# Transformer layer with gated feed-forward and sparse plus dilated attention

A Trainium2 kernel in Tile, and a series of changes to it. Each change is traced through the code, then its result is given.

The kernel runs normalised feed-forward and attention stages over 512 tokens of width 1024, holding most fp32 matmul operands as a high and a low part and forming most of their products with three matmuls in `mm3`. In `ffn`, the loop over 22 tiles of 128 hidden features computes the gate and up projections into PSUM banks, applies `AF.Silu` on ScalarE and multiplies on VectorE. The down projection is a two-by-two block product in seven multiplications: token halves and even or odd feature tiles split the activations, feature parity and column halves split the weights. `ffn` forms the activation sums `x`, `ev` and `y` and stores four weight sums per tile pair in `tdram`; `ffn_down` multiplies them and combines the results in banks `a`, `b`, `c`, `d` and tiles `u2`, `c22`. Tiles share slots by tag, and the framework derives the waits between DMA queues and engines from the tile accesses.

## The inputs

The reference program's inputs, by name, type and shape:

~~~text
x: float32 [1, 512, 1024]
ffn1_pre: float32 [1, 1024]
ffn1_post: float32 [1, 1024]
ffn1_w_gate: float32 [1, 1024, 2816]
ffn1_w_up: float32 [1, 1024, 2816]
ffn1_w_down: float32 [1, 2816, 1024]
mix_pre: float32 [1, 1024]
mix_post: float32 [1, 1024]
w_in: float32 [1, 1024, 5656]
nsa_pe_k: float32 [1, 32, 64]
nsa_w_ck1: float32 [1, 2048, 256]
nsa_w_ck2: float32 [1, 256, 64]
nsa_pe_v: float32 [1, 32, 64]
nsa_w_cv1: float32 [1, 2048, 256]
nsa_w_cv2: float32 [1, 256, 64]
w_nsa_o: float32 [1, 512, 1024]
w_dil_o: float32 [1, 256, 1024]
w_mix_out: float32 [1, 1024, 1024]
ffn2_pre: float32 [1, 1024]
ffn2_post: float32 [1, 1024]
ffn2_w_gate: float32 [1, 1024, 2816]
ffn2_w_up: float32 [1, 1024, 2816]
ffn2_w_down: float32 [1, 2816, 1024]
~~~

## The kernel

This version passes the check below. Parts that the changes do not touch are left out, as marked.

~~~python
from contextlib import ExitStack
import concourse.bass as bass
import concourse.tile as tile
from concourse import mybir
from concourse.masks import make_identity
F32 = mybir.dt.float32
F32R = mybir.dt.float32r
BF16 = mybir.dt.bfloat16
I32 = mybir.dt.int32
AF = mybir.ActivationFunctionType
OP = mybir.AluOpType
AX = mybir.AxisListType
PSUM = bass.MemoryType.PSUM
P = 128
D = 1024
S = 512
KT = D // P
NT = S // P
DFF = 2816
NF = DFF // P
MIX_TAIL = 8
BUSY = 4, 2, 8, 4, 4
GATES_AHEAD = 4
LAG = 2
EPS = 1e-6
NCMP = 31
FILL = 1e36
FLOOR = 1e32
C_Q, C_KC, C_VC, C_KS, C_VS, C_KW, C_VW, C_G = 0, 512, 640, 768, 896, 1024, 1152, 1280
C_QD, C_KD, C_VD, C_GA = 1304, 2072, 2840, 3608
SLOTS = dict(x=8, Q=4, KA=4, KB=4, V=4, CP=4, W=2, SP=11, PT=8, of=2, ring=3, CB=1)
ACT_TAGS = dict(E=["Q"] * 4 + ["KA"] * 4 + ["KB"] * 4 + ["x"] * 8 + ["of"] * 2, X=["SP"] * 11,
                O=["PT"] * 8 + ["W"] * 2 + ["CB"], Y=["CP"] * 4 + ["V"] * 2)
SPLIT_TAGS = dict(X=["Q"] * 4 + ["KA"] * 2, O=["V"] * 2 + ["KA"] * 2 + ["KB"] * 4 + ["SP"] * 11 + ["PT"] * 3,
                  Y=["PT"] * 5 + ["W"] * 2 + ["CB"] + ["Q"] * 4)
HOLD_TAGS = ["W"] * 2 + ["Q"] * 4 + ["KA"] * 2 + ["V"] * 2 + ["CB", "ring"]
PS_BUFS = dict(S=3, T=2, V=1, F=2)
PS_TAGS = [t for t in PS_BUFS for _ in range(PS_BUFS[t])]
AFTER_FFN, AFTER_MIX = ("SS", "FF", "SS", "TT"), ("SS", "TT", "FF", "SV")
class Layer:
    def __init__(self, ctx, tc, a):
        self.tc, self.nc, self.a = tc, tc.nc, a
        self.pool = ctx.enter_context(tc.tile_pool(name="sb", bufs=1))
        self.psum = ctx.enter_context(tc.tile_pool(name="ps", bufs=1, space=PSUM))
        self.nps = 0
        self.consts()
    def slot(self, tag, dt=F32, shape=(P, S)):
        return self.pool.tile(list(shape), dt, name=tag + "_s", tag=tag, bufs=SLOTS[tag])
    def sbt(self, tag, shape, dt=F32, bufs=1):
        return self.pool.tile(list(shape), dt, name=tag + "_t", tag=tag, bufs=bufs)
    def bank(self, tag=None):
        if tag is None:
            tag = PS_TAGS[self.nps % 8]
            self.nps += 1
        return self.psum.tile([P, S], F32, name="pb_" + tag, tag="p" + tag, bufs=PS_BUFS[tag])
    def consts(self):
        nc, a = self.nc, self.a
        self.ident = self.sbt("ident", [P, P])
        make_identity(nc, self.ident)
        self.mhalf = self.sbt("mhalf", [P, 1])
        nc.vector.memset(self.mhalf, -0.5)
    def raw(self, src, shape):
        r = self.pool.tile([P] + list(shape), F32, name="raw", tag="raw", bufs=3)
        self.nc.sync.dma_start(r, src)
        return r
    def wpair(self, shape):
        n = 1
        for s in shape:
            n *= s
        out = []
        for tag in ("whi", "wlo"):
            w = self.pool.tile([P, 1024], F32R, name=tag, tag=tag, bufs=3)[:, :n]
            if len(shape) == 2:
                w = w.rearrange("p (a b) -> p a b", b=shape[1])
            out.append(w)
        return out
    def split(self, dsthi, dstlo, src):
        self.last_cast = self.nc.scalar.copy(dsthi, src).ins
        self.nc.vector.tensor_sub(dstlo, src, dsthi.bitcast(F32))
    def wslots(self, src, tag):
        out = [], []
        for h in range(2):
            w = [self.slot(tag, F32R).rearrange("p (k f) -> p k f", k=4) for _ in range(2)]
            self.split(w[0], w[1], src[:, 4 * h:4 * h + 4])
            for o, v in zip(out, w):
                o.extend(v[:, k] for k in range(4))
        return out
    def ktiles(self, w):
        return [[v[:, k] for k in range(KT)] for v in w]
    def wsplit(self, src, shape):
        hi, lo = self.wpair(shape)
        self.split(hi, lo, src)
        return hi, lo
    def mm3(self, out, lhi, llo, rhi, rlo, start, stop, skip=False):
        mm = self.nc.tensor.matmul
        mm(out, lhi, rhi, start=start, stop=False, skip_group_check=skip)
        mm(out, lhi, rlo, start=False, stop=False, skip_group_check=skip)
        mm(out, llo, rhi, start=False, stop=stop, skip_group_check=skip)
    def meansq(self, src, n, f=1.0, junk=None):
        if junk is None:
            junk = self.sbt("junk", [P, S], BF16)
        s = self.sbt("ss", [P, 1], bufs=8)
        self.nc.scalar.activation(junk[:, :n], src, AF.Square, scale=f * D ** -0.5, accum_out=s)
        return s
    def rstd(self, parts, f=1.0):
        nc = self.nc
        eps = f * f * EPS
        v = self.sbt("rs", [P, 1], bufs=4)
        if len(parts) == 2:
            nc.vector.tensor_scalar(v, parts[0], parts[1], eps, op0=OP.add, op1=OP.add)
        else:
            nc.vector.tensor_scalar(v, parts[0], eps, None, op0=OP.add)
        r = self.sbt("rs2", [P, 1], bufs=4)
        nc.gpsimd.tensor_tensor(out=r, in0=v, in1=self.mhalf, op=OP.pow)
        return r
    def gains(self, vecs):
        out = []
        for v in vecs:
            gs = [self.slot("CP") for _ in range(2)] if v is not None else None
            for h in range(2 if gs else 0):
                self.nc.sync.dma_start(gs[h], v[h * S:(h + 1) * S].partition_broadcast(P))
            out.append(gs)
        return out
    def row_spread(self, v, tags):
        nc = self.nc
        ones = self.sbt("ones", [1, P])
        nc.vector.memset(ones, 1.0)
        out = []
        for h in range(2):
            row = self.slot("SP")[0:1]
            nc.scalar.dma_start(row, v[h * S:(h + 1) * S].unsqueeze(0))
            b = self.bank(tags[h])
            nc.tensor.matmul(b, ones, row, start=True, stop=True)
            out.append(b)
        return out
    def new_xT(self):
        self.xht = self.sbt("xh", [P, KT, S], F32R)
        self.xlt = self.sbt("xl", [P, KT, S], F32R)
        self.xh = [self.xht[:, k] for k in range(KT)]
        self.xl = [self.xlt[:, k] for k in range(KT)]
    def squares(self, t):
        return [self.meansq(x, S) for x in self.x[2 * t:2 * t + 2]]
    def norm_steps(self, t, pre, tags):
        nc = self.nc
        xn = self.sbt("tmp", [P, D], bufs=2)
        c = slice(t * P, (t + 1) * P)
        xh, xl = self.xht, self.xlt
        pt = {}
        def scale(h, r):
            hc = slice(h * S, (h + 1) * S)
            nc.vector.scalar_tensor_tensor(xn[:, hc], self.x[2 * t + h], r, pre[h], op0=OP.mult, op1=OP.mult)
        def transpose(h):
            pt[h] = self.bank(tags[h])
            for j in range(4):
                nc.tensor.transpose(pt[h][:, j * P:(j + 1) * P], xn[:, (4 * h + j) * P:(4 * h + j + 1) * P], self.ident)
        def cast(h):
            self.last_cast = nc.scalar.copy(xh[:, 4 * h:4 * h + 4, c], pt[h].rearrange("p (j c) -> p j c", j=4)).ins
        def rest(h):
            ks = slice(4 * h, 4 * h + 4)
            nc.vector.tensor_sub(xl[:, ks, c], pt[h].rearrange("p (j c) -> p j c", j=4), xh[:, ks, c].bitcast(F32))
        return scale, transpose, cast, rest
    def norm_T(self, t, pre, tags, sq=None):
        r = self.rstd(sq or self.squares(t))
        scale, transpose, cast, rest = self.norm_steps(t, pre, tags)
        for h in range(2):
            scale(h, r)
        def transposes():
            for h in range(2):
                transpose(h)
                cast(h)
                rest(h)
        return transposes
    def down(self, acts, wload, nk, tail, tags, post, finish):
        nc = self.nc
        gain = None
        self.pending = []
        ms0, y0 = [], []
        for d in range(2):
            banks = [self.bank(tag) for tag in ("STFV", "STFS")[d]]
            held = []
            def mm(t, k, w):
                c = slice(t * P, (t + 1) * P)
                hi, lo = acts[k]
                self.mm3(banks[t], hi[:, c], lo[:, c], w[0], w[1], k == 0, k == nk - 1)
            for k0 in range(0, nk, 2):
                src = wload(d, k0)
                if d == 1 and k0 >= nk - tail:
                    for j in range(2):
                        w = [self.slot(tags.pop(0), F32R) for _ in range(2)]
                        self.split(w[0], w[1], src[:, j])
                        held.append((k0 + j, w))
                else:
                    hi, lo = self.wsplit(src, [2, S])
                    for j in range(2):
                        for t in range(NT):
                            mm(t, k0 + j, (hi[:, j], lo[:, j]))
            if d == 0:
                gain = post()
                for t in range(NT):
                    ms0.append(self.meansq(banks[t], S))
                    nc.vector.tensor_mul(banks[t], banks[t], gain[0][0])
                    y0.append(banks[t])
                continue
            for t in range(NT):
                for k, w in held:
                    mm(t, k, w)
                if t in (1, 2) and self.pending:
                    self.pending.pop(0)()
                r = self.rstd([ms0[t], self.meansq(banks[t], S)])
                y1 = self.slot("ring")
                nc.vector.tensor_mul(y1, banks[t], gain[0][1])
                for x, y in ((self.x[2 * t], y0[t]), (self.x[2 * t + 1], y1)):
                    nc.vector.scalar_tensor_tensor(x, y, r, x, op0=OP.mult, op1=OP.add)
                finish(t, gain[1])
    def ffn(self, wg, wu, wd, post, finish, xsrc, aside=None):
        nc = self.nc
        raws = {}
        first = {}
        self.later = []
        def unit(n, f, slots=False):
            w = {"g": wg, "u": wu}[n]
            if self.pre_split:
                return self.pre_split.pop(0)
            if f % 2 == 0:
                raws[n] = self.raw(w[:, f * P:(f + 2) * P].rearrange("(k p) f -> p k f", p=P), [KT, 2 * P])
            src = raws[n][:, :, (f % 2) * P:(f % 2 + 1) * P]
            if slots:
                return self.wslots(src, "SP")
            return self.ktiles(self.wsplit(src, [KT, P]))
        def mms(w, b, lo, hi):
            c = slice(lo, hi)
            for k in range(KT):
                self.mm3(b[:, c], w[0][k], w[1][k], self.xh[k][:, c], self.xl[k][:, c], k == 0, k == KT - 1)
        def weight_sums(p):
            b = wd[2 * p * P:(2 * p + 2) * P].rearrange("(e p) (h d) -> p e h d", p=P, h=2)
            r = self.sbt("tmp", [P, 2, S], bufs=2)
            add = lambda dst, src: nc.gpsimd.dma_start(dst, src, accum_op=OP.add)
            nc.sync.dma_start(r, b[:, :, 1])
            add(r[:, 1], b[:, 0, 1])
            add(r[:, 0], b[:, 0, 0])
            nc.sync.dma_start(self.tdram[p][:, 2:4], r)
            self.later.append((p, b, r))
            if len(self.later) > 1:
                sums_end()
        def sums_end():
            p, b, r = self.later.pop(0)
            add = lambda dst, src: nc.gpsimd.dma_start(dst, src, accum_op=OP.add)
            add(r[:, 0], b[:, 1, 1])
            nc.sync.dma_start(self.tdram[p][:, 0], r[:, 0])
            add(r[:, 0], b[:, 1, 0])
            nc.sync.dma_start(self.tdram[p][:, 1], r[:, 0])
        todo = [(n, f) for f in range(NF) for n in "gu"]
        for tag, (n, f) in zip("TTFS", todo):
            w = unit(n, f, len(first) == 3)
            b = self.bank(tag)
            first[n, f] = w, b
            mms(w, b, 0, 2 * P)
            if len(first) in (2, 3) and self.pending:
                self.pending.pop(0)()
        self.nps = 7
        tags = {n: list(v) for n, v in ACT_TAGS.items()}
        E, O, X, Y = [], [], [], []
        for f in range(NF):
            p, odd = divmod(f, 2)
            if f == 2 and aside:
                aside()
            bs = []
            for n in "gu":
                if (n, f) in first:
                    w, b = first[n, f]
                    mms(w, b, 2 * P, S)
                else:
                    w = unit(n, f)
                    b = self.bank()
                    mms(w, b, 0, S)
                bs.append(b)
            act = self.slot(tags["O"].pop(0)) if odd else self.slot("ring")
            nc.scalar.activation(act, bs[0], AF.Silu)
            nc.vector.tensor_mul(act, act, bs[1])
            if not odd:
                ev = act
                weight_sums(p)
                if p == NF // 2 - 1:
                    sums_end()
                continue
            O.append(act)
            x = self.slot(tags["X"].pop(0))
            if p % 2 == 0:
                y = self.slot(tags["Y"].pop(0))
                Y.append(y)
            h = slice(0, 256), slice(256, 512)
            nc.vector.tensor_sub(x[:, h[0]], ev[:, h[1]], act[:, h[1]])
            nc.vector.tensor_sub(x[:, h[1]], ev[:, h[0]], ev[:, h[1]])
            nc.vector.tensor_sub(ev[:, h[1]], x[:, h[0]], ev[:, h[0]])
            nc.vector.tensor_add(y[:, h[p % 2]], act[:, h[0]], ev[:, h[1]])
            X.append(x)
            hi, lo = [self.slot(tags["E"].pop(0), F32R) for _ in range(2)]
            self.split(hi, lo, ev)
            E.append((hi, lo))
        self.ffn_down(E, O, X, Y, wd, post, finish, xsrc)
    def ffn_down(self, E, O, X, Y, wd, post, finish, xsrc):
        nc = self.nc
        NP = NF // 2
        tags = {n: list(v) for n, v in SPLIT_TAGS.items()}
        wdv = wd.rearrange("(a e p) d -> e p a d", e=2, p=P)
        weights = {"B11": lambda a, n: wdv[0][:, a:a + n, 0:S], "B21": lambda a, n: wdv[1][:, a:a + n, 0:S],
                   "B22": lambda a, n: wdv[1][:, a:a + n, S:D]}
        for i, nm in enumerate(("T2", "T4", "T1", "T3")):
            weights[nm] = lambda a, n, i=i: self.tdram[a:a + n, :, i].rearrange("a p d -> p a d")
        xh = self.sbt("xh", [P, KT, S], F32R)
        xl = self.sbt("xl", [P, KT, S], F32R)
        parts = {"X": [], "O": [], "Y": []}
        def split_next(nm):
            src = {"X": X, "O": O, "Y": Y}[nm]
            i = len(parts[nm])
            if i == len(src):
                return
            if nm == "X" and i < KT:
                hi, lo = xh[:, i], xl[:, i]
            else:
                hi, lo = [self.slot(tags[nm].pop(0), F32R) for _ in range(2)]
            c = slice(0, 256) if nm == "Y" and i == len(src) - 1 else slice(0, S)
            self.split(hi[:, c], lo[:, c], src[i][:, c])
            parts[nm].append((hi, lo))
        def product(a, wname, banks, start, stop, side=None, tail=0, keep=None, between=None):
            held = []
            def mm(t, k, w):
                hi, lo = a(k, t)
                self.mm3(banks[t], hi, lo, w[0], w[1], start and k == 0, stop and k == NP - 1, True)
            for k0 in range(0, NP, 4):
                n = min(4, NP - k0)
                r = self.raw(weights[wname](k0, n), [n, S])
                for k1 in range(0, n, 2):
                    m = min(2, n - k1)
                    if keep and k0 + k1 + m > NP - tail:
                        for j in range(m):
                            w = [self.slot(keep.pop(0), F32R) for _ in range(2)]
                            self.split(w[0], w[1], r[:, k1 + j])
                            held.append((k0 + k1 + j, w))
                        continue
                    hi, lo = self.wsplit(r[:, k1:k1 + m], [m, S])
                    for j in range(m):
                        k = k0 + k1 + j
                        if k >= NP - tail:
                            held.append((k, (hi[:, j], lo[:, j])))
                        else:
                            for t in range(2):
                                mm(t, k, (hi[:, j], lo[:, j]))
                        if side:
                            side(k)
            for t in range(2):
                for k, w in held:
                    mm(t, k, w)
                if t == 0 and between:
                    between()
        def half(lst, off):
            return lambda k, t: [v[:, off + t * P:off + (t + 1) * P] for v in lst[k]]
        def quarter(k, t):
            o = (k % 2) * 256 + t * P
            return [v[:, o:o + P] for v in parts["Y"][k // 2]]
        a = [self.bank("F") for _ in range(2)]
        product(half(E, 0), "B11", a, True, False, lambda k: k % 2 == 0 and split_next("X"))
        u2 = [self.slot("ring") for _ in range(2)]
        for t in range(2):
            nc.scalar.copy(u2[t], a[t])
        b = [self.bank("S") for _ in range(2)]
        product(half(E, 256), "T2", b, True, True, lambda k: split_next("X"))
        for t in range(2):
            nc.vector.tensor_add(u2[t], b[t], u2[t])
        c = [self.bank("T") for _ in range(2)]
        product(half(parts["X"], 256), "T3", c, True, False, lambda k: k % 2 == 0 and split_next("O"))
        c22 = [self.slot("of") for _ in range(2)]
        for t in range(2):
            nc.vector.tensor_add(c[t], c[t], u2[t])
            nc.scalar.copy(c22[t], c[t])
        d = [self.bank("S"), self.bank("V")]
        product(half(parts["X"], 0), "T1", d, True, False, lambda k: split_next("O"))
        for t in range(2):
            nc.vector.tensor_sub(c22[t], d[t], c22[t])
            nc.vector.tensor_sub(d[t], d[t], u2[t])
        self.load_x(xsrc)
        gain = post()
        product(half(parts["O"], 0), "B21", a, False, True, lambda k: split_next("Y"))
        self.pending = []
        ms = {}
        def scaled(t, h, y):
            ms[t, h] = self.meansq(y, S, 2.0)
            nc.vector.tensor_mul(y, y, gain[0][h])
        def update(t, ys, r=None):
            if r is None:
                r = self.rstd([ms[t, 0], ms[t, 1]], 2.0)
            for h in range(2):
                x = self.x[2 * t + h]
                nc.vector.scalar_tensor_tensor(x, ys[h], r, x, op0=OP.mult, op1=OP.add)
        for t in range(2):
            scaled(t, 0, a[t])
        for t in range(2):
            scaled(2 + t, 1, c22[t])
        product(quarter, "B22", d, False, True, None, 4, None, lambda: scaled(0, 1, d[0]))
        scaled(1, 1, d[1])
        for t in range(2):
            update(t, (a[t], d[t]))
        for t in range(2):
            finish(t, gain[1])
        def between():
            scaled(2, 0, c[0])
            while self.pending:
                self.pending.pop(0)()
        product(half(parts["O"], 256), "T4", c, False, True, None, 6, list(HOLD_TAGS), between)
        update(2, (c[0], c22[0]))
        finish(2, gain[1])
        r = self.rstd([self.meansq(c[1], S, 2.0), ms[3, 1]], 2.0)
        nc.vector.tensor_mul(c[1], c[1], gain[0][0])
        update(3, (c[1], c22[1]), r)
        finish(3, gain[1])
    def wcols(self, segs):
        w = self.a["w_in"][0]
        n = sum(s[1] for s in segs)
        r = self.pool.tile([P, KT, n], F32, name="raw", tag="raw", bufs=3)
        o = 0
        for c, m in segs:
            self.nc.sync.dma_start(r[:, :, o:o + m], w[:, c:c + m].rearrange("(k p) f -> p k f", p=P))
            o += m
        return r
    def proj_T(self, src, bank=None, part=None, w=None):
        if w is None:
            w = [[v[:, k] for k in range(KT)] for v in self.wsplit(src, [KT, P])]
        if bank is None:
            bank = self.bank("F")
        c = slice(*(part or (0, S)))
        for k in range(KT):
            self.mm3(bank[:, c], w[0][k], w[1][k], self.xh[k][:, c], self.xl[k][:, c], k == 0, k == KT - 1)
        return bank, w
    def k_parts(self, b, perm):
        nc = self.nc
        kz = [self.slot("KB", F32R) for _ in range(2)]
        for half in range(2):
            nc.gpsimd.memset(kz[half][64 - 64 * half:128 - 64 * half].bitcast(F32), 0.0)
        k0, k1 = self.slot("KA", F32R), self.slot("KA", F32R)
        nc.scalar.copy(kz[0][0:64], perm(b[0:64]))
# ... lines 441 to 446 left out
    def q_parts(self, b, perm):
        nc = self.nc
        q0, q1 = self.slot("Q", F32R), self.slot("Q", F32R)
        nc.scalar.mul(q0[0:64], perm(b[0:64]), 0.125)
        nc.scalar.mul(q1[64:128], perm(b[64:128]), 0.125)
        nc.vector.scalar_tensor_tensor(q0[64:128], perm(b[0:64]), 0.125, q0[0:64].bitcast(F32), op0=OP.mult, op1=OP.subtract)
        nc.vector.scalar_tensor_tensor(q1[0:64], perm(b[64:128]), 0.125, q1[64:128].bitcast(F32), op0=OP.mult, op1=OP.subtract)
        return q0, q1
    def scores(self, out, q, ka, kb, half, qc, kc):
        mm = self.nc.tensor.matmul
        mm(out, q[:, qc], ka[:, kc], start=True, stop=False)
        mm(out, q[:, qc], kb[half][:, kc], start=False, stop=True)
    def softmax_rows(self, p, s, w, st_m, st_d):
        nc = self.nc
        nc.vector.tensor_tensor_reduce(p, s, w, -1.0, FLOOR, OP.add, OP.min, st_m)
        nc.scalar.activation(p, p, AF.Exp, bias=st_m, scale=-1.0, accum_out=st_d)
    def distances(self):
        nc = self.nc
        di = self.slot("SP", I32)
        nc.gpsimd.iota(di, pattern=[[-1, S]], base=S - P, channel_multiplier=1)
        self.dm = self.sbt("dm", [P, S])
        nc.vector.tensor_copy(self.dm, di)
        nc.gpsimd.affine_select(out=self.dm, in_=self.dm, pattern=[[-1, S]], base=S - P, channel_multiplier=1,
                                compare_op=OP.is_ge, fill=FILL)
        ci = self.slot("SP", I32)[:, :P].rearrange("p (t c) -> p t c", c=32)
        nc.gpsimd.iota(ci, pattern=[[P, NT], [-16, 32]], base=-31, channel_multiplier=1)
        self.cd = self.sbt("cd", [P, NT, 32])
        nc.vector.tensor_copy(self.cd, ci)
        nc.gpsimd.affine_select(out=self.cd, in_=self.cd, pattern=[[P, NT], [-16, 32]], base=-31, channel_multiplier=1,
                                compare_op=OP.is_ge, fill=FILL)
    def positions(self):
        nc = self.nc
        pe = self.slot("SP")
        nc.sync.dma_start(pe[0:16, 0:P], self.a["nsa_pe_k"][0].rearrange("(j r) d -> j (r d)", r=2))
        nc.sync.dma_start(pe[16:32, 0:P], self.a["nsa_pe_v"][0].rearrange("(j r) d -> j (r d)", r=2))
        b = self.bank("T")
        nc.tensor.transpose(b[:, 0:32], pe[0:32, 0:P], self.ident[0:32, 0:32])
        self.pe = self.sbt("pe", [P, 2, 16])
        nc.vector.tensor_copy(self.pe, b[:, 0:32].rearrange("p (a j) -> p a j", a=2))
    def block_rows(self, b):
        nc = self.nc
        kc = [self.slot("SP") for _ in range(2)]
        for g in range(2):
            rows = b[64 * g:64 * g + 64]
            nc.scalar.copy(kc[g][0:64], rows)
            nc.vector.tensor_copy(kc[g][64:128, 0:S - 1], rows[:, 1:S])
        return kc
    def blocks(self, which, kc):
        nc = self.nc
        gf = self.sbt("tmp", [P, 16, 2, NCMP], bufs=2)
        for g in range(2):
            kv = kc[g].rearrange("p (b s) -> p s b", s=16)
# ... lines 499 to 503 left out
        for u in range(4):
            t = self.slot("PT", F32R).rearrange("p (j a m) -> p j a m", j=4, a=2)
            nc.gpsimd.memset(t[:, :, :, m:64].bitcast(F32), 0.0)
            self.split(t[:, :, 0, 0:m], t[:, :, 1, 0:m], gf[:, 4 * u:4 * u + 4].rearrange("p j g b -> p j (g b)"))
            out.append(t.rearrange("p j a m -> p j (a m)"))
        return out
    def w_cmp(self, which):
        return self.a["nsa_w_ck1" if which == 0 else "nsa_w_cv1"][0].rearrange("(j p) n -> p j n", p=P)
    def hidden_early(self, which):
        r = self.raw(self.w_cmp(which)[:, 0:8], [8, 256])
        out = []
        for i in range(0, 8, 2):
            hi, lo = [self.slot("x", F32R).rearrange("p (j n) -> p j n", j=2) for _ in range(2)]
            self.split(hi, lo, r[:, i:i + 2])
            out.extend((hi[:, j], lo[:, j]) for j in range(2))
        return out
    def hidden(self, which, gs, early):
# ... lines 521 to 523 left out
        out = self.hid[:, 256 * which:256 * which + 256]
        r = self.raw(w1[:, 8:16], [8, 256])
        for u in range(4):
            if u < 2:
# ... lines 528 to 534 left out
    def gelu(self):
        nc = self.nc
        m = 2 * NCMP
        x, u1 = self.slot("SP")[0:m], self.slot("SP")[0:m]
        nc.scalar.copy(x, self.hid[64:64 + m])
        nc.vector.tensor_add(x, self.hid[0:m], x)
        nc.scalar.activation(u1, x, AF.Square)
        nc.vector.tensor_scalar(u1, u1, 0.044715, 1.0, op0=OP.mult, op1=OP.add)
        nc.vector.tensor_mul(u1, u1, x)
        nc.scalar.activation(u1, u1, AF.Tanh, scale=0.7978845608028654)
        nc.vector.scalar_tensor_tensor(u1, u1, 1.0, x, op0=OP.add, op1=OP.mult)
        return u1
    def compressed(self, u1):
# ... lines 548 to 551 left out
        for v in hs:
            nc.gpsimd.memset(v.bitcast(F32), 0.0)
        for c in range(4):
            nc.tensor.transpose(tb[:, c * m:(c + 1) * m], u1[:, c * P:(c + 1) * P], self.ident[0:m, 0:m])
# ... lines 556 to 559 left out
        wh, wl = self.wpair([4, P])
        for which, w2 in enumerate((self.a["nsa_w_ck2"][0], self.a["nsa_w_cv2"][0])):
            r2 = self.sbt("w2", [P, 2, 64], bufs=2)
            nc.sync.dma_start(r2, w2.rearrange("(k p) n -> p k n", p=P))
            for i in range(2 - which):
                c = slice(2 * which, 2 * which + 2), slice(64 * i, 64 * i + 64)
# ... lines 566 to 576 left out
        self.vcs = [self.sbt(f"vcs{half}", [P, 2 * 64], F32R) for half in range(2)]
        for half, v in enumerate(self.vcs):
            nc.gpsimd.memset(v.bitcast(F32), 0.0)
            rows = slice(32 * half, 32 * half + 32)
            self.split(v[rows, 0:64], v[rows, 64:128], o[rows])
            far = slice(64 + 32 * half, 96 + 32 * half)
            nc.scalar.copy(v[far], v[rows].bitcast(F32))
    def v_weights(self, n=280):
        nc = self.nc
        ws = []
        w = self.a["w_in"][0].rearrange("(k p) f -> p k f", p=P)
        for k0, nk in ((0, 3), (3, 3), (6, 2)):
            r = self.pool.tile([P, nk, n], F32, name="raw", tag="raw", bufs=3)
            o = 0
            for c, m in ((C_VS, P), (C_VW, P), (C_G, 24)):
                nc.sync.dma_start(r[:, :, o:o + m], w[:, k0:k0 + nk, c:c + m])
                o += m
            ws.append(self.wsplit(r, [nk, n]))
        return ws
    def v_nsa(self, ws, n=280):
# ... lines 597 to 599 left out
        for t in range(NT):
# ... lines 601 to 610 left out
            nc.scalar.activation(self.gate[:, t], b[:, 256:280], AF.Exp, scale=-1.0)
        nc.vector.tensor_scalar(self.gate, self.gate, 1.0, None, op0=OP.add)
        nc.vector.reciprocal(self.gate, self.gate)
    def gated(self, d, n, g):
        nc = self.nc
        nc.vector.tensor_scalar(d, d, 1e-30, None, op0=OP.max)
        nc.vector.reciprocal(d, d)
        nc.vector.tensor_mul(d, d, g)
    def cmp_pair(self, i, q):
# ... lines 620 to 631 left out
        nc.vector.tensor_add(p, sc[:, :, 1], p)
        m = self.sbt("cm", [P, 8], bufs=2)
        d = self.sbt("cden", [P, 8], bufs=2)
        nc.vector.tensor_reduce(m, p, axis=AX.X, op=OP.max)
        nc.vector.tensor_scalar(m, m, -FLOOR, None, op0=OP.max)
        nc.vector.tensor_sub(p, p, m.unsqueeze(2).to_broadcast([P, 8, 32]))
        nc.scalar.activation(p, p, AF.Exp)
        nc.vector.tensor_reduce(d, p, axis=AX.X, op=OP.add)
        g = self.gate.rearrange("p t (h n) -> p t h n", n=3)[:, :, i:i + 5:4, 0]
        self.gated(d.rearrange("p (t h) -> p t h", h=2), 8, g)
# ... lines 642 to 649 left out
    PLACE = {3: (0, 0), 2: (1, 0), 0: (1, 384), 1: (2, 0)}
    TPLACE = {0: (0, 0), 1: (1, 0), 3: (1, 384), 2: (2, 0)}
    def hb_scores(self, q, ka, kb, half, w):
        st = self.sbt("st", [P, 2, NT], bufs=4)
        pt = [self.slot("SP") for _ in range(3)]
        for n, ts in ((0, (3,)), (1, (2, 0)), (2, (1,))):
# ... lines 656 to 665 left out
    def hb_probs(self, st, pt, gate):
        nc = self.nc
        self.gated(st[:, 1], NT, gate)
        for t in (3, 2, 0, 1):
# ... lines 670 to 673 left out
            else:
                nc.gpsimd.tensor_scalar(pp, pp, st[:, 1, t:t + 1], None, op0=OP.mult)
        out = {}
        for kbs in ((0,), (1, 3), (2,)):
# ... lines 678 to 693 left out
    def hb_values(self, probs, br, half, out, first):
        for kk in range(NT):
            v = self.vn[kk][:, 2 * br + half].rearrange("p h d -> p (h d)")
            for pi, pp in enumerate(probs[kk]):
                self.nc.tensor.matmul(out[:, kk * P:S], v, pp, start=first and kk == 0 and pi == 0, stop=False,
                                      skip_group_check=True)
    def fold(self, dst, half, top, bot):
        nc = self.nc
        rows = slice(64 * half, 64 * half + 64)
        far, near = (bot, top) if half == 0 else (top, bot)
        nc.scalar.copy(dst[rows], far)
        nc.vector.tensor_add(dst[rows], near, dst[rows])
    def nsa(self, fillers):
        nc = self.nc
        ident = lambda v: v
        r = self.wcols([(C_KC, 256)])
        src = [r[:, :, 0:P], r[:, :, P:2 * P]]
# ... lines 711 to 713 left out
        for s, tag in zip(src + src2, "FFSV"):
            w = self.wslots(s, "SP") if tag == "V" else None
            early.append(self.proj_T(s, self.bank(tag), (0, 2 * P), w))
            if len(early) in (2, 3):
                self.pending.pop(0)()
        for n, (b, w) in enumerate(early):
            self.proj_T(None, b, (2 * P, S), w)
        rows = [self.block_rows(b) for b, _ in early[:2]]
# ... lines 722 to 732 left out
        probs = {}
        for n in range(len(heads) + LAG):
            if n < len(heads) and n % 4 == 0:
                i = n // 4
                b, _ = self.proj_T(self.wcols([(i * 64, 64), (256 + i * 64, 64)]))
# ... lines 738 to 741 left out
            if m >= 0:
                i, half, br = heads[m]
                probs[m] = self.hb_probs(*live.pop(m), self.gate[:, :, (i + 4 * half) * 3 + 1 + br])
            if n < len(heads):
                i, half, br = heads[n]
                h = i + 4 * half
# ... lines 748 to 752 left out
            if m >= 0:
                i, half, br = heads[m]
                if br == 0:
                    out = self.bank("V")
                    if half == 0:
                        of = self.slot("of")
                self.hb_values(probs.pop(m), br, half, out, br == 0)
                if br == 1:
                    nc.tensor.matmul(out, self.vcs[half], cmps[i], start=False, stop=True, skip_group_check=True)
# ... lines 762 to 777 left out
    def merge_unit(self, u):
        if u % 2 == 0:
            self.mraw = self.wcols([(C_GA + u * P, 2 * P)])
        b, _ = self.proj_T(self.mraw[:, :, (u % 2) * P:(u % 2 + 1) * P])
        s = self.slot("ring")
        self.nc.scalar.copy(s, b)
        self.nc.sync.dma_start(self.gdram[u], s)
    def dil(self, fillers):
        nc = self.nc
        perms = [lambda v: v] + [lambda v: v.rearrange("p (n r) -> p r n", r=4)] * 2
        slopes = [2.0 ** (-8.0 * (n + 1) / 12) for n in range(12)]
        base = self.slot("of")
        base0, base2 = base[:, 0:256], base[:, 256:256 + P]
        nc.gpsimd.affine_select(out=base0, in_=self.dm[:, 256:512], pattern=[[1, 256]], base=0, channel_multiplier=-1,
                                compare_op=OP.is_ge, fill=FILL)
        r4 = self.slot("W", I32)
        nc.gpsimd.iota(r4[:, 0:P], pattern=[[-1, P]], base=P, channel_multiplier=1)
        nc.vector.tensor_single_scalar(r4[:, 0:P], r4[:, 0:P], 3, op=OP.bitwise_and)
        nc.vector.tensor_copy(base2, r4[:, 0:P])
# ... lines 797 to 799 left out
        def project(g, j):
            if j == 0:
                bias[g] = []
                for n in range(2 if g == 0 else 1):
                    w = self.slot("W")
                    width = 256 if g == 0 else P
                    for m in range(S // width):
# ... lines 807 to 809 left out
                        bias[g].append(o)
                stats.append(self.sbt(f"dst{g}", [P, NT, 4, 2]))
                probs.append([])
                raws["q"] = self.wcols([(C_QD + 256 * g, 256)])
# ... lines 814 to 818 left out
        def attend(g, j, q, kb, ka):
            st = stats[g]
            for half in range(2):
# ... lines 822 to 824 left out
                if g == 0:
                    for ts in ((1, 2), (3, 0)):
                        pt = self.slot("SP")
                        b = self.bank("S")
                        blocks = []
                        for n, t in enumerate(ts):
                            lo = max(0, t - 1) * P
                            ncol = (t + 1) * P - lo
# ... lines 833 to 849 left out
            if j == 1 and g:
                nc.sync.dma_start(self.sdram[g - 1].rearrange("(n r) c -> n r c", r=4), st.rearrange("p t h s -> p t (h s)"))
        prev = None
        for g in range(3):
# ... lines 854 to 861 left out
        for g in range(2):
            n_ = self.sbt(f"nat{g}", [P, NT, 4, 2])
            nc.sync.dma_start(n_.rearrange("p t h s -> p t (h s)"), self.sdram[g].rearrange("(t p) c -> p t c", p=P))
            nat.append(n_)
        mn = self.sbt("mn", [P, NT, 4])
# ... lines 867 to 880 left out
        for g in range(3):
# ... lines 882 to 884 left out
            else:
                nc.sync.dma_start(self.fdram[g - 1].rearrange("(t p) c -> p t c", p=P), fac[g])
                f = self.sbt(f"gf{g}", [P, NT, 4])
                nc.sync.dma_start(f, self.fdram[g - 1].rearrange("(n r) c -> n r c", r=4))
                gf.append(f)
        vt = []
        vtags = ["Q"] * 4 + ["KA"] * 4 + ["V"] * 4
        def keep(b, g, t):
            v = self.slot(vtags[4 * g + t], F32R).rearrange("p (n h d) -> p n h d", n=4, h=2)
            src = b.rearrange("p (n d) -> p n d", n=4)
            nc.scalar.copy(v[:, :, 0], src)
            nc.vector.tensor_sub(v[:, :, 1], src, v[:, :, 0].bitcast(F32))
            return v
# ... lines 898 to 910 left out
        for k0 in range(0, KT, 2):
            if k0 % 4 == 0:
                r = self.raw(wv[k0 * P:(k0 + 4) * P].rearrange("(k p) f -> p k f", p=P), [4, S])
            w = self.wsplit(r[:, k0 % 4:k0 % 4 + 2], [2, S])
            for j in range(2):
# ... lines 916 to 921 left out
        def value(g, t, hh):
            return vt[g][t][:, hh].rearrange("p h d -> p (h d)")
        def transposed(g, hh):
# ... lines 925 to 937 left out
            for kbs in ((0, 2), (1, 3)):
                b = self.bank("T")
                o, places = 0, []
                for kk in kbs:
                    qts = [t for t in (kk, kk + 1) if t < NT]
                    for n, t in enumerate(qts):
                        blk = pr[t][:, P:2 * P] if t == kk and t > 0 else pr[t][:, 0:P]
                        nc.tensor.transpose(b[:, o + n * P:o + (n + 1) * P], blk, self.ident)
                    places.append((kk, slice(kk * P, (kk + len(qts)) * P), slice(o, o + len(qts) * P)))
                    o += len(qts) * P
                hi, lo = self.slot("PT", F32R), self.slot("PT", F32R)
# ... lines 949 to 994 left out
    def mixer(self, post, finish):
# ... lines 996 to 1001 left out
        def fill(n):
            def f():
                for _ in range(n):
                    u = next(units, None)
                    if u is not None:
                        self.merge_unit(u)
            return f
        count = [0]
        def fill_half():
            count[0] += 1
            if count[0] % 3 == 2:
                fill(1)()
# ... lines 1014 to 1021 left out
        def load_gates(d):
            if d < KT:
                gates.append([self.slot("KB" if d < 2 else "SP") for _ in range(2)])
                for g, u in zip(gates[d], (d, 8 + d)):
                    nc.sync.dma_start(g, self.gdram[u])
        for d in range(GATES_AHEAD):
            load_gates(d)
        for d in range(KT):
            if d % 2 == 0:
                r = self.pool.tile([P, 4, 256], F32, name="raw", tag="raw", bufs=3)
# ... lines 1032 to 1056 left out
        def wload(d, k0):
            if k0 % 4 == 0:
                raw["r"] = self.raw(wm[k0 * P:(k0 + 4) * P, d * S:(d + 1) * S].rearrange("(a p) d -> p a d", p=P), [4, S])
            return raw["r"][:, k0 % 4:k0 % 4 + 2]
        self.load_x(self.xdram)
        self.down(ys, wload, KT, MIX_TAIL, ["SP"] * 11 + ["CB"] + ["KB"] * 4, post, finish)
    def load_x(self, src):
        self.x = []
        for t in range(NT):
            for h in range(2):
                x = self.slot("x")
                self.nc.sync.dma_start(x, src[t * P:(t + 1) * P, h * S:(h + 1) * S])
                self.x.append(x)
    def run(self, out):
# ... lines 1071 to 1075 left out
        def lx(t):
            for h in range(2):
                nc.sync.dma_start(self.x[2 * t + h], a["x"][0][t * P:(t + 1) * P, h * S:(h + 1) * S])
        ET = mybir.EngineType
        w1 = {"g": a["ffn1_w_gate"][0], "u": a["ffn1_w_up"][0]}
        self.pre_raw = {n: self.pool.tile([P, KT, 2 * P], F32, name="raw", tag="raw", bufs=3) for n in "gu"}
        def lw(n, i, k0=0, k1=KT):
            c = slice(i * P, (i + 1) * P)
            nc.sync.dma_start(self.pre_raw[n][:, k0:k1, c],
                              w1[n][k0 * P:k1 * P, c].rearrange("(k p) f -> p k f", p=P))
# ... lines 1086 to 1089 left out
        def keep_busy(n):
            for i in range(n):
                nc.tensor.transpose(idle[:, (i % 4) * P:(i % 4 + 1) * P], self.ident, self.ident)
# ... lines 1093 to 1112 left out
            def whi(k):
                nc.scalar.copy(hi[:, k:k + 4], src[:, k:k + 4])
            def wlo(k):
                nc.vector.tensor_sub(lo[:, k:k + 4], src[:, k:k + 4], hi[:, k:k + 4].bitcast(F32))
# ... lines 1117 to 1146 left out
        self.pending = [t2, t3]
        def boundary(post, pre, store, tags=None):
            def load():
                return self.gains((post, pre))
            def finish(t, gain):
                if store is not None:
                    for h in range(2):
                        nc.sync.dma_start(store[t * P:(t + 1) * P, h * S:(h + 1) * S], self.x[2 * t + h])
                if pre is not None:
                    if t == 0:
                        self.new_xT()
                    self.pending.append(self.norm_T(t, gain, tags[t]))
            return load, finish
# ... lines 1160 to 1164 left out
_INS = ['x', 'ffn1_pre', 'ffn1_post', 'ffn1_w_gate', 'ffn1_w_up', 'ffn1_w_down',
# ... lines 1166 to 1168 left out
def build(tc, *aps):
    with ExitStack() as ctx:
        layer = Layer(ctx, tc, dict(zip(_INS, aps)))
        layer.run(aps[len(_INS)][0])
def kernel(**inputs):
# ... lines 1174 to 1178 left out
    for name in _INS:
        a = np.ascontiguousarray(inputs[name])
        arrays[f"in_{name}_dram"] = a
        args.append(nc.dram_tensor(f"in_{name}_dram", a.shape, mybir.dt.from_np(a.dtype), kind="ExternalInput").ap())
    args.append(nc.dram_tensor("out_0_dram", (1, S, D), F32, kind="ExternalOutput").ap())
# ... lines 1184 to 1188 left out
~~~

## The check

Each version is built for the chip and then run in the instruction-level simulator with its race detector on. The run must end, and the outputs must be finite and agree with the reference within bounds. A version can fail by a data race (a PSUM bank conflict among them), a semaphore race, a deadlock, NaN or inf, wrong values, a read of memory that it has not written, or a refusal by the build. The simulator fills memory that was never written with NaN and refuses most reads of bytes that still belong to an earlier tile. Tile gives a tile its slot at its first write; tiles of one tag take their slots in the order in which the code first writes them, while other ready work may be reordered; a deadlock over slots is found when the kernel is built.

## Change 1, to the kernel above

~~~diff
--- before.py
+++ after.py
@@ -216,7 +216,6 @@
         nc = self.nc
         raws = {}
         first = {}
-        self.later = []
         def unit(n, f, slots=False):
             w = {"g": wg, "u": wu}[n]
             if self.pre_split:
@@ -232,23 +231,15 @@
             for k in range(KT):
                 self.mm3(b[:, c], w[0][k], w[1][k], self.xh[k][:, c], self.xl[k][:, c], k == 0, k == KT - 1)
         def weight_sums(p):
-            b = wd[2 * p * P:(2 * p + 2) * P].rearrange("(e p) (h d) -> p e h d", p=P, h=2)
-            r = self.sbt("tmp", [P, 2, S], bufs=2)
-            add = lambda dst, src: nc.gpsimd.dma_start(dst, src, accum_op=OP.add)
-            nc.sync.dma_start(r, b[:, :, 1])
-            add(r[:, 1], b[:, 0, 1])
-            add(r[:, 0], b[:, 0, 0])
-            nc.sync.dma_start(self.tdram[p][:, 2:4], r)
-            self.later.append((p, b, r))
-            if len(self.later) > 1:
-                sums_end()
-        def sums_end():
-            p, b, r = self.later.pop(0)
-            add = lambda dst, src: nc.gpsimd.dma_start(dst, src, accum_op=OP.add)
-            add(r[:, 0], b[:, 1, 1])
-            nc.sync.dma_start(self.tdram[p][:, 0], r[:, 0])
-            add(r[:, 0], b[:, 1, 0])
-            nc.sync.dma_start(self.tdram[p][:, 1], r[:, 0])
+            r = self.raw(wd[2 * p * P:(2 * p + 2) * P].rearrange("(e p) d -> p e d", p=P), [2, D])
+            b11, b12, b21, b22 = r[:, 0, 0:S], r[:, 0, S:D], r[:, 1, 0:S], r[:, 1, S:D]
+            t3 = self.sbt("tmp", [P, D], bufs=2)[:, 0:S]
+            nc.vector.tensor_sub(t3, b22, b12)
+            nc.vector.tensor_sub(b12, b12, b11)
+            nc.vector.tensor_sub(b22, b22, b12)
+            nc.vector.tensor_sub(b21, b21, b22)
+            nc.sync.dma_start(self.tdram[p][:, 3], t3)
+            nc.sync.dma_start(self.tdram[p][:, 0:3], r.rearrange("p e d -> p (e d)")[:, S:4 * S])
         todo = [(n, f) for f in range(NF) for n in "gu"]
         for tag, (n, f) in zip("TTFS", todo):
             w = unit(n, f, len(first) == 3)
@@ -280,8 +271,6 @@
             if not odd:
                 ev = act
                 weight_sums(p)
-                if p == NF // 2 - 1:
-                    sums_end()
                 continue
             O.append(act)
             x = self.slot(tags["X"].pop(0))
@@ -289,10 +278,10 @@
                 y = self.slot(tags["Y"].pop(0))
                 Y.append(y)
             h = slice(0, 256), slice(256, 512)
-            nc.vector.tensor_sub(x[:, h[0]], ev[:, h[1]], act[:, h[1]])
+            nc.vector.tensor_add(x[:, h[0]], ev[:, h[1]], act[:, h[1]])
             nc.vector.tensor_sub(x[:, h[1]], ev[:, h[0]], ev[:, h[1]])
             nc.vector.tensor_sub(ev[:, h[1]], x[:, h[0]], ev[:, h[0]])
-            nc.vector.tensor_add(y[:, h[p % 2]], act[:, h[0]], ev[:, h[1]])
+            nc.vector.tensor_sub(y[:, h[p % 2]], act[:, h[0]], ev[:, h[1]])
             X.append(x)
             hi, lo = [self.slot(tags["E"].pop(0), F32R) for _ in range(2)]
             self.split(hi, lo, ev)
@@ -305,7 +294,7 @@
         wdv = wd.rearrange("(a e p) d -> e p a d", e=2, p=P)
         weights = {"B11": lambda a, n: wdv[0][:, a:a + n, 0:S], "B21": lambda a, n: wdv[1][:, a:a + n, 0:S],
                    "B22": lambda a, n: wdv[1][:, a:a + n, S:D]}
-        for i, nm in enumerate(("T2", "T4", "T1", "T3")):
+        for i, nm in enumerate(("T1", "T4", "T2", "T3")):
             weights[nm] = lambda a, n, i=i: self.tdram[a:a + n, :, i].rearrange("a p d -> p a d")
         xh = self.sbt("xh", [P, KT, S], F32R)
         xl = self.sbt("xl", [P, KT, S], F32R)
@@ -376,8 +365,8 @@
         d = [self.bank("S"), self.bank("V")]
         product(half(parts["X"], 0), "T1", d, True, False, lambda k: split_next("O"))
         for t in range(2):
-            nc.vector.tensor_sub(c22[t], d[t], c22[t])
-            nc.vector.tensor_sub(d[t], d[t], u2[t])
+            nc.vector.tensor_add(c22[t], d[t], c22[t])
+            nc.vector.tensor_add(d[t], d[t], u2[t])
         self.load_x(xsrc)
         gain = post()
         product(half(parts["O"], 0), "B21", a, False, True, lambda k: split_next("Y"))
~~~

The change builds the weight sums with `nc.vector.tensor_sub` on a `raw` tile instead of accumulating DMAs, reorders `tdram`, and flips the signs that form `x`, `y`, `c22` and `d`. Two things are to be checked: whether the signs and `tdram` indices of T1 to T4 agree with every product that uses them, and whether the three `raw` slots suffice while `raws["g"]` and `raws["u"]` are live.

`weight_sums` loads one weight tile pair as `[2, D]`, so `b11` to `b22` are its quadrants. The subtractions give `t3` = B22-B12, `b12` = T1 = B12-B11, `b22` = T2 = B22-T1 and `b21` = T4 = B21-T2. Columns `S:4 * S` are `b12`, `b21`, `b22`, stored at 0, 1, 2, with `t3` at 3, as `("T1", "T4", "T2", "T3")` reads them.

With A for activations, `u2` = A11·B11+(A21+A22-A11)·T2. Adding (A11-A21)·T3 leaves `c` = A21·B11+A22·T2, and T4 turns it into A21·B11+A22·B21. `c22` adds (A21+A22)·T1 and becomes A21·B12+A22·B22. `d` = (A21+A22)·B22+A11·(B12-B22), and `y` times B22 makes it A11·B12+A12·B22. `a` stays A11·B11+A12·B21, so all four quadrants are algebraically right.

An even `f` takes at most three `raw` tiles: g, u and the sums. When the sums load, at most g and u have splits ahead, at the odd `f`; any earlier `raw` tile, such as the previous sums tile, has all its readers earlier. The next g and u loads follow those odd splits, so no load waits on a later reader.

Verdict: it passes the check.

Result: the version passed the check.

## Change 2, on top of change 1

~~~diff
--- before.py
+++ after.py
@@ -216,6 +216,7 @@
         nc = self.nc
         raws = {}
         first = {}
+        self.later = []
         def unit(n, f, slots=False):
             w = {"g": wg, "u": wu}[n]
             if self.pre_split:
@@ -278,10 +279,10 @@
                 y = self.slot(tags["Y"].pop(0))
                 Y.append(y)
             h = slice(0, 256), slice(256, 512)
-            nc.vector.tensor_add(x[:, h[0]], ev[:, h[1]], act[:, h[1]])
+            nc.vector.tensor_sub(x[:, h[0]], ev[:, h[1]], act[:, h[1]])
             nc.vector.tensor_sub(x[:, h[1]], ev[:, h[0]], ev[:, h[1]])
             nc.vector.tensor_sub(ev[:, h[1]], x[:, h[0]], ev[:, h[0]])
-            nc.vector.tensor_sub(y[:, h[p % 2]], act[:, h[0]], ev[:, h[1]])
+            nc.vector.tensor_add(y[:, h[p % 2]], act[:, h[0]], ev[:, h[1]])
             X.append(x)
             hi, lo = [self.slot(tags["E"].pop(0), F32R) for _ in range(2)]
             self.split(hi, lo, ev)
@@ -365,8 +366,8 @@
         d = [self.bank("S"), self.bank("V")]
         product(half(parts["X"], 0), "T1", d, True, False, lambda k: split_next("O"))
         for t in range(2):
-            nc.vector.tensor_add(c22[t], d[t], c22[t])
-            nc.vector.tensor_add(d[t], d[t], u2[t])
+            nc.vector.tensor_sub(c22[t], d[t], c22[t])
+            nc.vector.tensor_sub(d[t], d[t], u2[t])
         self.load_x(xsrc)
         gain = post()
         product(half(parts["O"], 0), "B21", a, False, True, lambda k: split_next("Y"))
~~~

The change swaps add and subtract where `x[:, h[0]]`, `y`, `c22` and `d` are formed, and sets `self.later` to an empty list in `ffn`. Two things are to be checked: whether `x`, `ev` and `y` pair with the signs that `weight_sums` gives T1 to T4, and whether the subtractions into `c22[t]` and `d[t]` combine the products into the right output quadrants.

`weight_sums` is untouched: T1 = B12-B11, T2 = B11-B12+B22, T3 = B22-B12 and T4 = B21-T2. With rows of A as token halves, `x` now holds A21-A22 and A11-A21, `ev[:, h[1]]` holds A21-A22-A11, and `y` holds A12+A21-A22-A11. So `u2` = A11·B11+(A21-A22-A11)·T2, and adding (A11-A21)·T3 gives `c` = A21·B11-A22·T2. Product "T4" adds A22·(B21-T2), which leaves `c` with -2·A22·T2 beyond A21·B11+A22·B21. The operands do not pair with these weights.

The bank `d` starts as (A21-A22)·(B12-B11). After `nc.vector.tensor_sub(d[t], d[t], u2[t])` and product "B22" it is -A11·B12+A12·B22+2·(A21-A22)·(B12-B11). The upper right quadrant should be A11·B12+A12·B22, so one term has its sign turned and another is extra. `c22` ends with A21·(B12-2·B11)+A22·(2·B11-2·B12+B22) instead of A21·B12+A22·B22.

Only `a` is right; `update` adds the other three into `x`. The assignment to `self.later` issues no instruction.

Verdict: it gives wrong values.

Result: the version gave wrong values.

~~~text
output 0 (1, 512, 1024): relative error 1.401e+00 (under 2e-2 is asked for); farthest at (0, 227, 588): 183.93455505371094 for -216.97564697265625
~~~

## Change 3, to the kernel above

~~~diff
--- before.py
+++ after.py
@@ -305,7 +305,7 @@
         wdv = wd.rearrange("(a e p) d -> e p a d", e=2, p=P)
         weights = {"B11": lambda a, n: wdv[0][:, a:a + n, 0:S], "B21": lambda a, n: wdv[1][:, a:a + n, 0:S],
                    "B22": lambda a, n: wdv[1][:, a:a + n, S:D]}
-        for i, nm in enumerate(("T2", "T4", "T1", "T3")):
+        for i, nm in enumerate(("T1", "T4", "T2", "T3")):
             weights[nm] = lambda a, n, i=i: self.tdram[a:a + n, :, i].rearrange("a p d -> p a d")
         xh = self.sbt("xh", [P, KT, S], F32R)
         xl = self.sbt("xl", [P, KT, S], F32R)
~~~

The change reorders the names that `ffn_down` maps to the third index of `tdram`, so that T1 is read at 0 and T2 at 2. Two things are to be checked: whether the sums that `weight_sums` and `sums_end` write at indices 0 and 2 of `tdram` are those the names now denote, and whether products "T2" and "T1" receive the weights that `half(E, 256)` and `half(parts["X"], 0)` require.

`weight_sums` loads B12 and B22 into `r`, adds B12 to `r[:, 1]` and B11 to `r[:, 0]`, and stores both at `2:4`: index 2 is B11+B12 and index 3 is B12+B22. `sums_end` adds B22 to `r[:, 0]` and stores B11+B12+B22 at index 0, then adds B21 for index 1. The new list therefore reads B11+B12+B22 as "T1" and B11+B12 as "T2".

`half(E, 256)` supplies A21-A22-A11, where rows of A are token halves. Multiplied by B11+B12 and added to A11·B11, it makes `u2` = (A21-A22)·(B11+B12)-A11·B12. `half(parts["X"], 0)` supplies A21-A22, so `d` starts as (A21-A22)·(B11+B12+B22). Subtracting `u2` leaves (A21-A22)·B22+A11·B12.

Product "B22" adds (A12+A21-A22-A11)·B22. The upper right quadrant ends as A11·B12+A12·B22 plus an excess (2·A21-2·A22-A11)·B22. `c22` carries the same excess, and `c` carries (A11-A21+A22)·B22. `update` adds these wrong rows to `x`.

Verdict: it gives wrong values.

Result: the version gave wrong values.

~~~text
output 0 (1, 512, 1024): relative error 1.389e+00 (under 2e-2 is asked for); farthest at (0, 148, 692): 224.79583740234375 for -193.71926879882812
~~~

## Change 4, to the kernel above

~~~diff
--- before.py
+++ after.py
@@ -289,10 +289,10 @@
                 y = self.slot(tags["Y"].pop(0))
                 Y.append(y)
             h = slice(0, 256), slice(256, 512)
-            nc.vector.tensor_sub(x[:, h[0]], ev[:, h[1]], act[:, h[1]])
+            nc.vector.tensor_add(x[:, h[0]], ev[:, h[1]], act[:, h[1]])
             nc.vector.tensor_sub(x[:, h[1]], ev[:, h[0]], ev[:, h[1]])
             nc.vector.tensor_sub(ev[:, h[1]], x[:, h[0]], ev[:, h[0]])
-            nc.vector.tensor_add(y[:, h[p % 2]], act[:, h[0]], ev[:, h[1]])
+            nc.vector.tensor_sub(y[:, h[p % 2]], act[:, h[0]], ev[:, h[1]])
             X.append(x)
             hi, lo = [self.slot(tags["E"].pop(0), F32R) for _ in range(2)]
             self.split(hi, lo, ev)
~~~

The change makes the first half of `x` a sum instead of a difference, and `y` a difference instead of a sum, in `ffn`. Two things are to be checked: whether the new `x`, `ev` and `y` match the signs of the sums that `weight_sums` and `sums_end` store in `tdram`, and whether the subtractions into `c22[t]` and `d[t]` in `ffn_down` suit the products these operands give.

The stored sums have plus signs throughout: `weight_sums` writes T1 = B11+B12 and T3 = B12+B22, and `sums_end` writes T2 = B11+B12+B22 and T4 = T2+B21. With rows of A as token halves, the edited lines make `x` hold A21+A22 and A11-A21. `ev[:, h[1]]` becomes A21+A22-A11, and `y` becomes A12-A21-A22+A11. Then `u2` = A11·B11+(A21+A22-A11)·T2, and adding (A11-A21)·T3 gives `c` = A21·B11+A22·T2. Product "T4" adds A22·(T2+B21). The lower left quadrant, which should be A21·B11+A22·B21, keeps 2·A22·T2 on top.

In `ffn_down`, `d` starts as (A21+A22)·(B11+B12). `nc.vector.tensor_sub(c22[t], d[t], c22[t])` yields A21·B12-A22·B22, where the second term needs a plus. `nc.vector.tensor_sub(d[t], d[t], u2[t])` yields A11·(B12+B22)-(A21+A22)·B22, and product "B22" leaves an excess 2·(A11-A21-A22)·B22 over A11·B12+A12·B22.

Three of the four quadrants are wrong when they are scaled and added to `x`.

Verdict: it gives wrong values.

Result: the version gave wrong values.

~~~text
output 0 (1, 512, 1024): relative error 1.396e+00 (under 2e-2 is asked for); farthest at (0, 467, 496): -250.41091918945312 for 169.73858642578125
~~~
